# A change to a kernel

A Trainium2 kernel in Tile for eight cores. Each change is traced through the code before it is run; then its result is given, and at the end why.

## The inputs

From the reference program:

~~~python
D_MODEL = 1024
BATCH = 1
SEQ = 1024
DEPTH = 1
DEC_BATCH = 1
DEC_SEQ = 1024
PAST_LEN = 128
F_WIDTH = D_MODEL
F_GROUPS = 4
F_GROUP_DIM = F_WIDTH // F_GROUPS
H_WIDTH = D_MODEL
H_ORDER = 2
N_DIR = 2
SHORT_CONV = 3
FILT_EMB = 33
FILT_BANDS = (FILT_EMB - 1) // 2
FILT_HIDDEN = 64
N_BRANCH = 2
RMS_EPS = 1e-6
DECAY_TARGET = 1e-2
FAST_DECAY_PCT = 0.3
SLOW_DECAY_PCT = 1.5
PROJ_COLS = 2 * F_WIDTH + (H_ORDER + 1) * H_WIDTH + H_WIDTH + N_BRANCH * D_MODEL
kernel_name = "fourier_hyena_gated_encoder"
_drawn_inputs = setup_float32
def setup_float32(seed: int = 0) -> dict:
    key = jax.random.key(0)
    ks = jax.random.split(key, 20)
    f32 = jnp.float32
    nrm = lambda k, shape, s: jax.random.normal(k, shape, f32) * s
    base_decay = jnp.abs(jnp.linspace(math.log(DECAY_TARGET) / FAST_DECAY_PCT,
                                      math.log(DECAY_TARGET) / SLOW_DECAY_PCT,
                                      H_WIDTH, dtype=f32))
    decay = jnp.broadcast_to(base_decay, (DEPTH, N_DIR, H_ORDER, H_WIDTH))
    decay = decay + nrm(ks[11], (DEPTH, N_DIR, H_ORDER, H_WIDTH), 0.1)
    return {
        "x_prompt": nrm(ks[0], (BATCH, SEQ, D_MODEL), 1.0),
        "x_sample": nrm(ks[1], (DEC_BATCH, DEC_SEQ, D_MODEL), 1.0),
        "g_pre": 1.0 + nrm(ks[2], (DEPTH, D_MODEL), 0.02),
        "w_in": nrm(ks[3], (DEPTH, D_MODEL, PROJ_COLS), D_MODEL ** -0.5),
        "w_short": nrm(ks[4], (DEPTH, SHORT_CONV, 3 * H_WIDTH), SHORT_CONV ** -0.5),
        "filt_w1": nrm(ks[5], (DEPTH, FILT_EMB, FILT_HIDDEN), FILT_EMB ** -0.5),
        "filt_b1": nrm(ks[6], (DEPTH, FILT_HIDDEN), 0.1),
        "filt_freq1": 1.0 + nrm(ks[7], (DEPTH, FILT_HIDDEN), 0.05),
        "filt_w2": nrm(ks[8], (DEPTH, FILT_HIDDEN, FILT_HIDDEN), FILT_HIDDEN ** -0.5),
        "filt_b2": nrm(ks[9], (DEPTH, FILT_HIDDEN), 0.1),
        "filt_freq2": 1.0 + nrm(ks[10], (DEPTH, FILT_HIDDEN), 0.05),
        "filt_w3": nrm(ks[12], (DEPTH, FILT_HIDDEN, N_DIR * H_ORDER * H_WIDTH),
                       FILT_HIDDEN ** -0.5),
        "filt_decay": decay,
        "hyena_d": nrm(ks[13], (DEPTH, H_ORDER, H_WIDTH), 0.1),
        "w_fourier_out": nrm(ks[14], (DEPTH, F_WIDTH, D_MODEL), F_WIDTH ** -0.5),
        "w_hyena_out": nrm(ks[15], (DEPTH, H_WIDTH, D_MODEL), H_WIDTH ** -0.5),
        "b_merge": nrm(ks[16], (DEPTH, N_BRANCH * D_MODEL), 0.01),
        "w_out": nrm(ks[17], (DEPTH, D_MODEL, D_MODEL), D_MODEL ** -0.5),
        "g_post": 1.0 + nrm(ks[18], (DEPTH, D_MODEL), 0.02),
    }
def setup_float32(seed=0):
    import zlib
    import numpy as np
    out = dict(_drawn_inputs(seed))
    spreads = {}
    factors = {'w_short': 4.295,
     'filt_w1': 6.69,
     'filt_b1': 8.0,
     'filt_freq1': 8.0,
     'filt_w2': 6.327,
     'filt_b2': 8.0,
     'filt_freq2': 8.0,
     'filt_w3': 6.168,
     'filt_decay': 8.0,
     'hyena_d': 3.872,
     'w_hyena_out': 4.272,
     'b_merge': 8.0,
     'g_post': 12.266,
     'w_fourier_out': 3.627}
    for name, (base, spread) in spreads.items():
        noise = np.random.default_rng([zlib.crc32(name.encode()), seed]).standard_normal(out[name].shape)
        drawn = base * np.exp(spread * noise) if base else spread * noise
        out[name] = __import__('jax').numpy.asarray(drawn.astype(out[name].dtype))
    for name, factor in factors.items():
        out[name] = (out[name] * factor).astype(out[name].dtype)
    return out
def setup_inputs():
    return {k: jnp.asarray(v).astype(jnp.bfloat16) for k, v in setup_float32(0).items()}
~~~

## The kernel

This version passes the check below. Parts that the changes do not touch are left out, as marked.

~~~python
import math
from contextlib import ExitStack
import ml_dtypes
import numpy as np
import concourse.bass as bass
from concourse import mybir
from concourse.kernels.custom_comms.mesh import tile_mesh_alltoall_device
from concourse.libnrt import CoreAddress, get_dma_mask_from_physical
from concourse.replica_groups import logical_to_physical_core_id
BF = mybir.dt.bfloat16
F32 = mybir.dt.float32
U16 = mybir.dt.uint16
ALU = mybir.AluOpType
ACTF = mybir.ActivationFunctionType
GROUPS = [list(range(8))]
NP_BF = ml_dtypes.bfloat16
L = 1024
MAGIC = float(1.5 * 2**23)
def input_shard_spec():
    rows = (None, ("core_a", "core_b", "hbm"), None)
    return {"x_prompt": rows, "x_sample": rows}
def _tiles(a):
    return a.reshape(-1, 128, a.shape[1]).transpose(1, 0, 2).reshape(128, -1)
def _constants():
# ... lines 25 to 35 left out
    FC = np.cos(w0 * np.outer(n + 0.5, k))
    FS = np.sin(w0 * np.outer(n + 0.5, k))
# ... lines 38 to 40 left out
    IC = (FC * w).T
    IS = (FS * w).T
# ... lines 43 to 56 left out
    for half in range(2):
        kk = half * 64 + np.arange(64)
        pd = 2 * math.pi * (np.outer(m, kk) % 256) / 256
        cd = np.concatenate([np.cos(pd) / 16, np.sin(pd) / 16], axis=1)
        if half == 0:
            cd[:, 64] = np.cos(math.pi * m) / 16
        ch = np.concatenate([kk, [128 + 64 * half], 256 - kk[:0:-1]])
        pos = {x: i for i, x in enumerate(ch)}
        pm = np.zeros((128, 128))
        sc, sn = np.zeros((128, 128)), np.zeros((128, 128))
        for i, x in enumerate(ch):
# ... lines 68 to 73 left out
            if x > 0:
                sn[64 + f, i] = -1.0 if x < 128 else 1.0
        sg = np.where(np.arange(128) < (65 if half == 0 else 64), 1.0, -1.0)[:, None]
        four.append(np.concatenate([_tiles(cd), pm, sc, sn, sg], axis=1))
    c["four"] = np.stack(four)
# ... lines 79 to 85 left out
    def feat(pos):
        bands = np.linspace(np.float32(1e-4), np.float32(15), 16, dtype=np.float32).astype(np.float64)
        ang = (2.0 * math.pi * pos / L)[:, None] * bands[None]
        z = np.concatenate([(pos / (L - 1))[:, None], np.cos(ang), -np.sin(ang)], axis=1)
        return z.T
    nn = np.concatenate([np.arange(-1, 257), np.arange(511, 769)]).astype(np.float64)
# ... lines 92 to 101 left out
def _gather_to_rank0(tc, cc, every, mine, sems):
    n = len(sems)
    w = mine.shape[1] // n
    for arm in tc.SwitchCoreId([mybir.EngineType.Pool], n=256):
# ... lines 106 to 109 left out
        for j, sem in enumerate(sems):
            sl = slice(j * w, j * w + w)
            if rank == 0:
                cc.wait_inc(sem, sum(m.bit_count() for m in masks[1:]), acquire=[every[:, 1:8, sl]])
            else:
                cc.remote_dma(every[:, rank, sl], mine[:, sl], remote_sem=sem, pid=dst.pnc, routing_id=dst.rid, dma_engine_mask=masks[rank])
def kernel(tc, ins, outs):
    nc = tc.nc
    C = {k: nc.inline_tensor(v, name="const_" + k) for k, v in _constants().items()}
    w_in = ins["w_in"][0]
    w_in3 = w_in.rearrange("(k p) c -> p k c", p=128)
    xs = (ins["x_prompt"][0], ins["x_sample"][0])
    V = nc.vector
    TT = nc.vector.tensor_tensor
    with ExitStack() as es:
        P = lambda name, bufs=1: es.enter_context(tc.sbuf_pool(name=name, bufs=bufs))
        one = P("one")
# ... lines 127 to 129 left out
        c4 = P("c4", 6)
        c2 = P("c2", 6)
        f2 = P("f2", 3)
        s2 = P("s2", 8)
        work = P("work", 2)
        ps = es.enter_context(tc.psum_pool(name="ps", bufs=3))
        pf = es.enter_context(tc.psum_pool(name="pf", bufs=3))
        pt = es.enter_context(tc.psum_pool(name="pt", bufs=2))
        def psum():
            return ps.tile([128, 512], F32, name="acc")
        def psumf():
            return pf.tile([128, 512], F32, name="accf")
        def psumt():
            return pt.tile([128, 1024], BF, name="tacc")
        def big(name):
            return b8.tile([128, 4096], BF, name=name, tag="b8")
        def wt(name):
            return b4.tile([128, 8, 256], BF, name=name, tag="b4")
        dma = nc.sync.dma_start
        dma2 = nc.scalar.dma_start
        dma3 = nc.gpsimd.dma_start
        EN = mybir.EngineType
        HEAD = tc.manual_schedule(engines={EN.PE, EN.DVE, EN.Activation, EN.SP, EN.Pool})
        HEAD.__enter__()
        ones = one.tile([128, 128], BF, name="ones")
        V.memset(ones[:], 1.0)
        warm = one.tile([1, 2], F32, name="warm")
        V.memset(warm[:], 0.0)
        xown = [f2.tile([128, 1024], BF, name=f"xown{s}", tag="f2") for s in range(2)]
        misc = one.tile([128, 134], BF, name="misc")
        grow = f2.tile([1, 1024], BF, name="grow", tag="mir", bufs=1)
        arow = f2.tile([1, 512], BF, name="arow", tag="fy", bufs=1)
        z2 = c4.tile([66, 516], F32, name="z2", tag="c4")
        w1b = one.tile([66, 128], BF, name="w1b")
        w2b = one.tile([128, 64], BF, name="w2b")
        frow = f2.tile([1, 513], BF, name="frow", tag="fd", bufs=1)[:, 0:512].rearrange("p (i a b) -> p i a b", i=4, a=2)
        w3 = [one.tile([128, 4, 128], BF, name=f"w3{h}") for h in range(2)]
        tt = one.tile([128, 20], F32, name="tt")
        ad = one.tile([128, 4, 128], BF, name="ad")
        ident = misc[:, 6:134]
        onesf = one.tile([128, 128], F32, name="onesf")
        nhalf = one.tile([128, 1], F32, name="nhalf")
        hid = one.tile([128, 643], BF, name="hid")
        V.memset(w1b[:], 0.0)
        w2f = one.tile([128, 128], F32, name="w2f")
        V.memset(w2f[:], 0.0)
        V.memset(nhalf[:], -0.5)
        V.memset(onesf[:], 1.0)
        for h in range(2):
            V.memset(w3[h][64 - 64 * h : 128 - 64 * h], 0.0)
        V.memset(hid[:, 516:643], 0.0)
        dma(out=xown[0][:], in_=xs[0])
        dma2(out=misc[:], in_=C["misc"][:, :])
        dma(out=xown[1][:], in_=xs[1])
        nc.scalar.activation(warm[:], warm[:], ACTF.Silu)
        dma2(out=grow[:], in_=ins["g_pre"][0:1, :])
        dma2(out=z2[:], in_=C["z2"][:, :])
        for h in range(2):
            dma3(out=w1b[33 * h : 33 * h + 33, 64 * h : 64 * h + 64], in_=ins["filt_w1"][0])
        dma2(out=frow[:, 1], in_=ins["filt_b1"][0:1].unsqueeze(1).to_broadcast([1, 2, 64]))
        for i, nm in ((0, "filt_freq1"), (2, "filt_b2")):
            dma3(out=frow[:, i], in_=ins[nm][0:1].unsqueeze(1).to_broadcast([1, 2, 64]))
        pid = nc.partition_id()
        half = pid % 2
        wsec = one.tile([128, 5, 8, 128], BF, name="wsec")
        COLS = (2048, 3072, 4096, 5120)
        def load_sec(e):
            dma(out=wsec[:, e], in_=w_in3[:, :, bass.ds(COLS[e] + pid * 128, 128)])
        for h in range(2):
            dma(
                out=w3[h][64 * h : 64 * h + 64],
                in_=ins["filt_w3"][0].rearrange("k (f c) -> k f c", c=1024)[:, :, bass.ds(pid * 128, 128)],
            )
        load_sec(0)
        dcy = ins["filt_decay"][0].rearrange("a b c -> (a b) c")[:, bass.ds(pid * 128, 128)]
        dma(out=arow[:].rearrange("p (f c) -> p f c", f=4), in_=dcy.unsqueeze(0))
        dma(out=frow[:, 3], in_=ins["filt_freq2"][0:1].unsqueeze(1).to_broadcast([1, 2, 64]))
        dma(out=w2b[:], in_=ins["filt_w2"][0:1].to_broadcast([2, 64, 64]))
        dma(out=tt[:], in_=C["tt"][:, :])
        wsh = one.tile([128, 3, 3], BF, name="wsh")
        def spin(n, acc):
            for i in range(n):
                nc.tensor.matmul(acc[:, 0:128], ones[:], ones[:], start=(i == 0), stop=(i == n - 1))
        spin(20, psumf())
        own = [one.tile([128, 8, 128], BF, name=f"own{s}") for s in range(2)]
        xnT = [b16.tile([128, 8, 8, 128], BF, name=f"xnT{s}", tag="b16") for s in range(2)]
        xga, xgb = (c2.tile([128, 4, 128], F32, name=nm, tag="c2") for nm in ("xga", "xgb"))
        xg1 = c4.tile([128, 8, 128], F32, name="xg1", tag="c4")
        f4 = [one.tile([128, 2], F32, name=f"f4{i}") for i in range(2)]
        w1f = one.tile([66, 128], F32, name="w1f")
        gT = one.tile([128, 8], F32, name="gT")
        ss = [work.tile([128, 1], F32, name="ss") for s in range(2)]
        tps = [psumt() for s in range(2)]
        tp3 = [t[:].rearrange("p (k t) -> p k t", k=8) for t in tps]
        rstd = [work.tile([128, 1], F32, name="rstd") for s in range(2)]
        diag = [work.tile([128, 128], F32, name="diag") for s in range(2)]
        def turn(s):
            for kk in range(8):
                nc.tensor.transpose(tps[s][:, kk * 128 : kk * 128 + 128], xown[s][:, kk * 128 : kk * 128 + 128], ident)
        def power(s):
            V.tensor_scalar(ss[s][:], ss[s][:], 1e-6, None, ALU.add)
            nc.gpsimd.tensor_tensor(rstd[s][:], ss[s][:], nhalf[:], ALU.pow)
        def factor(s):
            V.tensor_scalar(diag[s][:], ident, rstd[s][:], None, ALU.mult)
            bc = psumf()
            nc.tensor.matmul(bc[:, 0:128], onesf[:], diag[s][:], start=True, stop=True)
            return bc
        def lift(xg, s, k0):
            for kk in range(4):
                nc.scalar.activation(xg[:, kk], tp3[s][:, k0 + kk], ACTF.Copy, scale=gT[:, k0 + kk : k0 + kk + 1])
        def scale(s, bc, k0, xg):
            TT(own[s][:, k0 : k0 + 4], xg, bc[:, 0:128].unsqueeze(1).to_broadcast([128, 4, 128]), ALU.mult)
        def column(h):
            facc = psumf()
            for i in range(2):
                nc.tensor.matmul(facc[:, i : i + 1], frow[:, 2 * h + i].rearrange("p a b -> p (a b)"), ones[0:1, 0:1], start=True, stop=True)
            V.tensor_copy(f4[h][:], facc[:, 0:2])
            V.tensor_scalar(f4[h][:, h : h + 1], f4[h][:, h : h + 1], 1.0 / (2 * math.pi), None, ALU.mult)
        for s in range(2):
            junk = s2.tile([128, 1024], BF, name="junk", tag="s2")
            nc.scalar.activation(junk[:], xown[s][:], ACTF.Square, scale=1.0 / 32, accum_out=ss[s][:])
        nc.scalar.copy(w1f[:], w1b[:])
        turn(0)
        gacc = psumf()
        for kk in range(8):
            nc.tensor.matmul(gacc[:, kk : kk + 1], grow[:, kk * 128 : kk * 128 + 128], ones[0:1, 0:1], start=True, stop=True)
        power(0)
        V.tensor_copy(gT[:], gacc[:, 0:8])
        spin(8, psumf())
        bc0 = factor(0)
        TT(xga[:], tp3[0][:, 0:4], gT[:, 0:4].unsqueeze(2).to_broadcast([128, 4, 128]), ALU.mult)
        lift(xgb, 0, 4)
        turn(1)
        lift(xg1, 1, 0)
        lift(xg1[:, 4:8], 1, 4)
        h1 = c4.tile([128, 516], F32, name="h1", tag="c4")
        SC = 6.2831850
        def layer(w, x):
            ps_ = [psum() for b in range(2)]
            for b in range(2):
                nc.tensor.matmul(ps_[b][:, :258], w[:], x[:, 258 * b : 258 * b + 258], start=True, stop=True)
            return ps_
        def wave(ps_, f, f0, out):
            us = [c2.tile([128, 258], F32, name="u", tag="c2") for b in range(2)]
            rnd = [c2.tile([128, 258], F32, name="rnd", tag="c2") for b in range(2)]
            for b in range(2):
                V.tensor_scalar(us[b][:], ps_[b][:, :258], f, f0, ALU.add, ALU.mult)
            for b in range(2):
                V.tensor_scalar(rnd[b][:], us[b][:], MAGIC, MAGIC, ALU.add, ALU.subtract)
            for b in range(2):
                TT(us[b][:], us[b][:], rnd[b][:], ALU.subtract)
                nc.scalar.activation(out[:, 258 * b : 258 * b + 258], us[b][:], ACTF.Sin, scale=SC)
        power(1)
        scale(0, bc0, 0, xga[:])
        column(0)
        l1 = layer(w1f, z2)
        bc1 = factor(1)
        scale(0, bc0, 4, xgb[:])
        for h in range(2):
            nc.scalar.copy(w2f[64 * h : 64 * h + 64, 64 * h : 64 * h + 64], w2b[64 * h : 64 * h + 64])
        wave(l1, f4[0][:, 1:2], f4[0][:, 0:1], h1)
        aacc = psumf()
        nc.tensor.matmul(aacc[:], ones[0:1, :], arow[:], start=True, stop=True)
        nc.scalar.activation(ad[:].rearrange("p f c -> p (f c)"), aacc[:], ACTF.Abs)
        column(1)
        scale(1, bc1, 0, xg1[:, 0:4])
        V.tensor_copy(wsec[0:1, 1, 0, 0:1], own[1][0:1, 3, 0:1])
        spin(24, psum())
        l2 = layer(w2f, h1)
        wave(l2, f4[1][:, 0:1], f4[1][:, 1:2], hid)
        scale(1, bc1, 4, xg1[:, 4:8])
        for rows, c0 in ((slice(0, 64), 0), (slice(64, 128), 259), (slice(0, 64), 258), (slice(64, 128), 1)):
            V.memset(hid[rows, c0 : c0 + 1], 0.0)
        ttx = one.tile([128, 20], F32, name="ttx")
        V.scalar_tensor_tensor(ttx[:], hid[:, 496:516], 0.0, tt[:], ALU.mult, ALU.add)
        kb = c4.tile([128, 4, 2, 256], BF, name="kb", tag="c4")
        fcs = one.tile([128, 2, 2, 512], BF, name="fcs")
        ics = one.tile([128, 2, 4, 256], BF, name="ics")
        dcol = one.tile([128, 2], BF, name="dcol")
        bm = one.tile([128, 16], BF, name="bm")
        for ap in (wsec[0:1, 2, 0, 0:1], wsec[0:1, 3, 0, 0:1], kb[0:1, 0, 0, 0:1], fcs[0:1, 0, 0, 0:1], ics[0:1, 0, 0, 0:1], bm[0:1, 0:1], dcol[0:1, 0:1], wsh[0:1, 0, 0:1]):
            V.tensor_copy(ap, own[1][0:1, 7, 0:1])
        HEAD.__exit__(None, None, None)
        load_sec(1)
        PARTS = ((0, 0, 4), (0, 4, 8), (1, 0, 8))
        with tc.collective(replica_groups=GROUPS, shared_outs=[xnT[0][:], xnT[1][:]], sems=3) as cc:
            for (s, k0, k1), sem in zip(PARTS, cc.sems):
                cc.remote_dma_broadcast_einops(
                    xnT[s][:].rearrange("p r k t -> p r (k t)")[:, :, k0 * 128 : k1 * 128],
                    own[s][:, k0:k1].rearrange("p k t -> p (k t)"),
                    remote_sem=sem,
                    repeat="R p f -> S p R f",
                )
            for (s, k0, k1), sem in zip(PARTS, cc.sems):
                cc.wait_inc(sem, 16, acquire=[xnT[s][:, :, k0:k1]])
        with nc.allow_non_contiguous_dma(reason="small"):
            dma(out=wsh[:], in_=ins["w_short"][0].rearrange("k (s c) -> c k s", c=1024)[bass.ds(pid * 128, 128)])
            dma(out=dcol[:], in_=ins["hyena_d"][0].rearrange("o c -> c o")[bass.ds(pid * 128, 128)])
        dma(out=kb[:].rearrange("p a b c -> p (a b c)"), in_=C["kb"][:, :])
        load_sec(2)
        load_sec(3)
        dma(out=fcs[:].rearrange("p a b c -> p (a b c)"), in_=C["fcs"][:, :])
        dma(out=ics[:].rearrange("p a b c -> p (a b c)"), in_=C["ics"][:, :])
        with nc.allow_non_contiguous_dma(reason="small"):
            dma(out=bm[:], in_=ins["b_merge"][0].rearrange("(k p) -> p k", p=128))
        def inproj(sec, s, hf):
            acc = pre.pop((sec, s, hf), None)
            k0 = 4 if acc else 0
            acc = acc or psumf()
            for kk in range(k0, 8):
                mm_ = nc.tensor.matmul(acc[:], wsec[:, sec, kk], xnT[s][:, 4 * hf : 4 * hf + 4, kk], start=(kk == 0), stop=(kk == 7))
                first_mm.setdefault((sec, s, hf), mm_)
            return acc
        pps, first_mm, pre, hts = {}, {}, {}, []
        def prefill(sec, hf):
            acc = pre[sec, 0, hf] = psumf()
            for kk in range(4):
                nc.tensor.matmul(acc[:], wsec[:, sec, kk], xnT[0][:, 4 * hf : 4 * hf + 4, kk], start=(kk == 0), stop=False)
        def hv_steps(sec, s, after=None):
            pp = f2.tile([128, 1026], BF, name="pp", tag="pp", bufs=3)
            nc.gpsimd.memset(pp[:, 0:1], 0.0)
            nc.gpsimd.memset(pp[:, 1025:1026], 0.0)
            pps[sec, s] = pp
            for hf in range(2):
                acc = inproj(sec, s, hf)
                with tc.issue_after(hts[after[hf]].ins) if after and after[hf] else ExitStack():
                    (V.tensor_copy if sec < 2 and s == 0 else nc.scalar.copy)(pp[:, 1 + hf * 512 : 513 + hf * 512], acc[:])
                yield
        def hv_in(sec, s):
            for _ in hv_steps(sec, s):
                pass
        def hv(sec, s):
            if (sec, s) not in pps:
                hv_in(sec, s)
            pp = pps[sec, s]
            t1 = s2.tile([128, 1024], BF, name=f"hv{sec}{s}", tag="s2")
            nc.scalar.activation(t1[:], pp[:, 1:1025], ACTF.Copy, scale=wshf[:, 1, sec : sec + 1])
            for tap, o in ((0, 0), (2, 2)):
                a0 = f2.tile([128, 1024], BF, name="a0", tag="f2")
                V.tensor_scalar(a0[:], pp[:, o : o + 1024], wshf[:, tap, sec : sec + 1], None, ALU.mult)
                TT(t1[:], t1[:], a0[:], ALU.add)
            return t1
        def gate_in(s):
            hgs = f2.tile([128, 1024], BF, name="hgs", tag="hgs", bufs=2)
            for hf in range(2):
                acc = inproj(3, s, hf)
                nc.scalar.activation(hgs[:, hf * 512 : hf * 512 + 512], acc[:], ACTF.Silu)
            return hgs
        hold = ExitStack()
        w3f = [t[:].rearrange("p f c -> p (f c)") for t in w3]
        adf = ad[:].rearrange("p f c -> p (f c)")
        asc, desc = 0, 1
        VAR = ((asc, 0, 1), (asc, 1, 0), (desc, 0, 259), (desc, 1, 260), (asc, 0, 259), (asc, 1, 258), (desc, 0, 1), (desc, 1, 2))
        Hb = big("H")
        H = Hb[:].rearrange("p (v i c) -> p v i c", v=8, i=2)
        def steps():
            for sec in range(2):
                yield from hv_steps(sec, 0, ((None, 1), (2, 4))[sec])
        v0 = steps()
        PEONLY = tc.manual_schedule(engines={mybir.EngineType.PE})
# ... lines 390 to 393 left out
        for v in range(8):
            rows, d_, c0 = VAR[v]
            ev = work.tile([128, 2, 256], BF, name="ev", bufs=3)
            pp = psum()
            for i in range(2):
                evx = nc.scalar.activation(ev[:, i], adf[:, d_ * 256 : d_ * 256 + 256], ACTF.Exp, scale=ttx[:, v * 2 + i : v * 2 + i + 1])
                nc.tensor.matmul(
                    pp[:, i * 256 : i * 256 + 256], hid[:, c0 + 128 * i : c0 + 128 * i + 128], w3f[rows][:, d_ * 256 : d_ * 256 + 256], start=True, stop=True
# ... lines 402 to 404 left out
            for _ in range({2: 2, 4: 1}.get(v, 0)):
                next(v0, None)
        PEONLY.__exit__(None, None, None)
        e5 = c2.tile([1, 4, 256], BF, name="e5", tag="c2")
        h5 = c2.tile([1, 4, 256], BF, name="h5", tag="c2")
        hold.enter_context(tc.issue_after(evx.ins))
        for b in range(2):
            p5 = psum()
            for d_ in range(2):
                v = 2 * b + d_
                nc.scalar.activation(e5[:, v], adf[0:1, d_ * 256 : d_ * 256 + 256], ACTF.Exp, scale=ttx[0:1, 16 + v : 17 + v])
                o = (257, 256, 515, 514)[v]
                nc.tensor.matmul(p5[:, d_ * 256 : d_ * 256 + 256], hid[:, o : o + 128], w3f[asc][:, d_ * 256 : d_ * 256 + 256], start=True, stop=True)
# ... lines 418 to 420 left out
        h5a = c2.tile([128, 4, 256], BF, name="h5a", tag="c2")
        nc.gpsimd.memset(h5a[:], 0.0)
        V.tensor_single_scalar(h5a[0:1].bitcast(U16), h5[:].bitcast(U16), 0x7FFF, ALU.bitwise_and)
        habs = [c4.tile([128, 2048], BF, name=f"habs{i}", tag="c4") for i in range(2)]
        for i in range(2):
            ab_ = nc.scalar.activation(habs[i][:], Hb[:, i * 2048 : i * 2048 + 2048], ACTF.Abs)
        hold.enter_context(tc.issue_after(ab_.ins))
        h0 = gate_in(0)
        hold.close()
# ... lines 430 to 432 left out
        for o in range(2):
            for i in range(16):
                nc.tensor.matmul(pn[:, o : o + 1], habs[i // 8][:, (i % 8) * 256 + o * 128 : (i % 8) * 256 + o * 128 + 128], ones[:, 0:1], start=(i == 0), stop=False)
            for v in range(4):
                pn_last = nc.tensor.matmul(pn[:, o : o + 1], h5a[:, v, o * 128 : o * 128 + 128], ones[:, 0:1], start=False, stop=(v == 3))
        with tc.issue_after(pn_last.ins):
            next(nxt)
        wfv = wt("wfv")
        wfT = wt("wfT")[:].rearrange("p (a b) c -> p a (b c)", a=2)
        dma(out=wfv[:], in_=w_in3[:, :, bass.ds((pid // 2) * 256, 256)])
        four = one.tile([128, 641], BF, name="four")
        dma(out=four[:], in_=C["four"][bass.ds(half, 1)].rearrange("o p f -> (o p) f"))
        cd = four[:, 0:256].rearrange("p (k c) -> p k c", k=2)
        perm, sel = four[:, 256:384], four[:, 384:640]
        dma(out=wsec[:, 4, :, 0:64], in_=w_in3[:, :, bass.ds(1024 + (pid // 2) * 256 + half * 64, 64)])
        dma(out=wsec[:, 4, :, 65:128], in_=w_in3[:, :, bass.ds(1024 + (pid // 2) * 256 + 129 + 64 * ((pid + 1) % 2), 63)])
        with nc.allow_non_contiguous_dma(reason="one column"):
            dma(out=wsec[:, 4, :, 64:65], in_=w_in3[:, :, bass.ds(1024 + (pid // 2) * 256 + 128 + half * 64, 1)])
        ft = wt("ft")[:].rearrange("p (a m i) l -> p a m i l", a=2, m=2)
        dma(out=ft.rearrange("p a m i l -> p (a m i l)"), in_=C["ft"][:, :])
        hold.enter_context(tc.issue_after(first_mm[1, 1, 1].ins))
        for cti in range(2):
            tp = psumt()
            for kk in range(8):
                nc.tensor.transpose(tp[:, kk * 128 : kk * 128 + 128], wfv[:, kk, cti * 128 : cti * 128 + 128], ident)
            nc.scalar.copy(wfT[:, cti], tp[:])
        wab = one.tile([128, 8, 128], BF, name="wab")
        for kk in range(0, 8, 4):
            acc = psumf()
            for b in range(4):
                for cti in range(2):
                    nc.tensor.matmul(acc[:, b * 128 : b * 128 + 128], wfT[:, cti, (kk + b) * 128 : (kk + b) * 128 + 128], cd[:, cti], start=(cti == 0), stop=(cti == 1))
            nc.scalar.copy(wab[:, kk : kk + 4], acc[:].rearrange("p (a b) -> p a b", a=4))
        hold.close()
        rn = one.tile([128, 2], F32, name="rn")
        dn = one.tile([128, 2], BF, name="dn")
        dnr = one.tile([1, 256], BF, name="dnr")
        wshf = one.tile([128, 3, 3], F32, name="wshf")
        with tc.issue_after(taps.ins):
            V.tensor_copy(wshf[:], wsh[:])
        PAIRS = (
# ... lines 474 to 477 left out
        Q = []
        for kn in range(3):
            (a, b), (xa, xb) = PAIRS[kn]
            F = c4.tile([128, 2, 2, 512], BF, name="F", tag="c4")
            f_ = lambda x: x.rearrange("p v i c -> p v (i c)")
            TT(F[:, 0], f_(a), f_(b), ALU.add)
            TT(F[:, 1], f_(a), f_(b), ALU.subtract)
            q_ = c4.tile([128, 4, 512], BF, name="Qk", tag="c4")
            TT(q_[:, 0:2], F[:, :, 0], F[:, :, 1], ALU.add)
            TT(q_[:, 2:4], F[:, :, 0], F[:, :, 1], ALU.subtract)
            TT(q_[0:1, 3, 0:256], h5[:, xa], h5[:, xb], ALU.add)
            TT(q_[0:1, 1, 0:256], h5[:, xa], h5[:, xb], ALU.subtract)
            if kn:
                TT(q_[:], q_[:], Q[0][:], ALU.subtract)
            Q.append(q_)
        Qm = one.tile([128, 3, 256], BF, name="Qm")
        for kn in range(3):
            nc.gpsimd.tensor_copy(Qm[:, kn], Q[kn][:, 0, 0:256])
        for kn in range(3):
            nc.gpsimd.tensor_tensor(Qm[0:1, kn], Qm[0:1, kn], Q[kn][0:1, 3, 0:256], ALU.subtract)
            nc.gpsimd.tensor_tensor(Q[kn][0:1, 0, 0:256], Q[kn][0:1, 0, 0:256], Q[kn][0:1, 3, 0:256], ALU.add)
        K0 = one.tile([128, 2, 2, 4, 128], BF, name="K0")
        KD = one.tile([128, 2, 2, 4, 2, 128], BF, name="KD")
        K0B = one.tile([1, 2, 128], BF, name="K0B")
        KDB = one.tile([1, 2, 2, 128], BF, name="KDB")
        def spectrum(kn, m):
            for par in range(2):
# ... lines 505 to 507 left out
                for b in range(2):
                    for i in range(2):
                        nc.tensor.matmul(
                            pk[:, b * 256 : b * 256 + 256],
                            kb[:, mat, i, b * 128 : b * 128 + 128],
                            Qm[:, kn] if mat == i == 0 and b else Q[kn][:, qi, i * 256 : i * 256 + 256],
                            start=(i == 0),
                            stop=(i == 1),
                        )
                src = pk[:].rearrange("p (q o c) -> p o q c", q=2, o=2)
                for o in range(2):
                    dst = K0[:, o, m, 2 * par : 2 * par + 2] if kn == 0 else KD[:, o, m, 2 * par : 2 * par + 2, kn - 1]
                    nc.scalar.copy(dst, src[:, o])
            if m == 0:
                pk = psum()
                for i in range(2):
                    nc.tensor.matmul(pk[:, 0:256], misc[:, 0:128], Q[kn][:, 0, i * 256 : i * 256 + 256], start=(i == 0), stop=(i == 1))
                nc.scalar.copy(K0B[:] if kn == 0 else KDB[:, :, kn - 1], pk[0:1, :256].rearrange("p (o c) -> p o c", o=2))
        for kn in range(3):
            spectrum(kn, 1)
# ... lines 528 to 530 left out
        for o in range(2):
            nc.tensor.matmul(pd[:, o * 128 : o * 128 + 128], dn[:, o : o + 1].to_broadcast([128, 128]), ident, start=True, stop=True)
        nc.scalar.copy(dnr[:], pd[0:1, 0:256])
        for kn in range(3):
            rw = Q[kn][0:1, 0:3:2, 0:256]
            TT(rw, rw, dnr[:].unsqueeze(1).to_broadcast([1, 2, 256]), ALU.subtract if kn else ALU.add)
            TT(Qm[0:1, kn], Qm[0:1, kn], dnr[:], ALU.subtract if kn else ALU.add)
            spectrum(kn, 0)
        blk = lambda t: t[:].rearrange("p (b t) -> p b t", b=2)
        marks, gate_src = [], []
        def forward(o, s, hi, lo, copy=nc.scalar.copy):
            eo = c2.tile([128, 2, 2, 256], BF, name="eo", tag="c2")
            TT(eo[:, 0], hi, lo, ALU.add)
            marks.append(TT(eo[:, 1], hi, lo, ALU.subtract))
            if o == 1:
# ... lines 546 to 552 left out
            eoT = c2.tile([128, 1024], BF, name="eoT", tag="c2")
            copy(eoT[:], tp[:])
            U = c4.tile([128, 2, 4, 2, 128], BF, name="U", tag="c4")
# ... lines 556 to 565 left out
        def multiply(o, U):
            Us = c2.tile([128, 2, 4, 128], BF, name="Us", tag="c2")
            TT(Us[:], U[:, :, :, 0], U[:, :, :, 1], ALU.add)
            A = c4.tile([128, 2, 4, 2, 128], BF, name="A", tag="c4")
            B = c4.tile([128, 2, 4, 2, 128], BF, name="B", tag="c4")
# ... lines 571 to 573 left out
            a_ = c2.tile([128, 2, 4, 128], BF, name="a_", tag="c2")
            b_ = c2.tile([128, 2, 4, 128], BF, name="b_", tag="c2")
# ... lines 576 to 578 left out
            TT(a_[:, 0], a_[:, 0], a_[:, 1], ALU.subtract)
            TT(a_[:, 1], b_[:, 0], b_[:, 1], ALU.add)
            Y = A
            TT(Y[:, 0], A[:, 0], A[:, 1], ALU.subtract)
            TT(Y[:, 1], B[:, 0], B[:, 1], ALU.add)
            for m in range(2):
                TT(Y[:, m], Y[:, m], a_[:, m].unsqueeze(2).to_broadcast([128, 4, 2, 128]), ALU.add)
            return Y
        def inverse(o, Y):
            EO = c2.tile([128, 2, 2, 256], BF, name="EO", tag="c2")
            for b in range(2):
                acc = psum()
                for m in range(2):
                    for i in range(4):
                        nc.tensor.matmul(acc[:, m * 256 : m * 256 + 256], Y[:, m, i, b], ics[:, m, i], start=(i == 0), stop=(i == 3))
                nc.scalar.activation(EO[:, b], acc[:].rearrange("p (m j) -> p m j", m=2), ACTF.Copy, scale=rn[:, o : o + 1])
            yy = c2.tile([128, 2, 2, 256], BF, name="yy", tag="c2")
            TT(yy[:, 0], EO[:, :, 0], EO[:, :, 1], ALU.add)
            TT(yy[:, 1], EO[:, :, 0], EO[:, :, 1], ALU.subtract)
            return yy
        def first(s):
            v_ = blk(vt[s])
            return forward(0, s, v_[:, :, 256:512], v_[:, :, 255::-1], V.tensor_copy)
        def middle(s, Y):
            yy = inverse(0, Y)
            g_ = blk(x1[s])
            zz = work.tile([128, 2, 2, 256], BF, name="zz", bufs=1)
            TT(zz[:, 0], yy[:, 0], g_[:, :, 256:512], ALU.mult)
            TT(zz[:, 1], yy[:, 1], g_[:, :, 255::-1], ALU.mult)
            return forward(1, s, zz[:, 0], zz[:, 1])
# ... lines 609 to 611 left out
        sg = one.tile([128, 1], F32, name="sg")
        nsg = one.tile([128, 1], F32, name="nsg")
        with tc.issue_after(marks[1].ins):
            V.tensor_copy(sg[:], four[:, 640:641])
            V.tensor_scalar(nsg[:], four[:, 640:641], -1.0, None, ALU.mult)
        x2 = []
        zhT = [one.tile([128, 8, 128], BF, name=f"zhT{s}") for s in range(2)]
        def gated(s, hgs):
            x_ = hv(2, s)
            TT(x_[:], x_[:], hgs[:], ALU.mult)
            x2.append(x_)
        def last(s, Y):
            yy = inverse(1, Y)
            zh = x2[s]
            g_ = blk(zh)
            TT(g_[:, :, 256:512], yy[:, 0], g_[:, :, 256:512], ALU.mult)
            TT(g_[:, :, 0:256], yy[:, 1, :, ::-1], g_[:, :, 0:256], ALU.mult)
            tile_mesh_alltoall_device(tc, zhT[s][:], zh[:].rearrange("p (r t) -> p r t", r=8), replica_groups=GROUPS)
        zfT = [one.tile([128, 8, 128], BF, name=f"zfT{s}") for s in range(2)]
        def fourier(s):
            ab = [psumf(), psumf()]
            for hf in range(2):
                for kk in range(8):
                    nc.tensor.matmul(ab[hf][:], wab[:, kk], xnT[s][:, 4 * hf : 4 * hf + 4, kk], start=(kk == 0), stop=(kk == 7))
            fd = f2.tile([128, 513], BF, name="fd", tag="fd", bufs=1)
            mir = f2.tile([128, 512], F32, name="mir", tag="mir", bufs=1)
            nc.scalar.copy(mir[:], ab[1][:])
            V.scalar_tensor_tensor(fd[:, 1:512], mir[:, 511:0:-1], sg[:], ab[0][:, 1:512], ALU.mult, ALU.add)
            V.tensor_copy(fd[:, 0:1], ab[0][:, 0:1])
            V.tensor_copy(fd[:, 512:513], mir[:, 0:1])
            ff = f2.tile([128, 2, 256], BF, name="ff", tag="fy", bufs=1)
            for a, sc_ in enumerate((sg, nsg)):
                V.scalar_tensor_tensor(ff[:, a], fd[:, 512:256:-1], sc_[:], fd[:, 0:256], ALU.mult, ALU.add)
            yield
            LCS = f2.tile([128, 4, 256], BF, name="LCS", tag="LCS", bufs=1)
            for i in range(0, 4, 2):
                acc = psumf()
                for b in range(2):
                    nc.tensor.matmul(acc[:, b * 256 : b * 256 + 256], ff[:, i // 2, b * 128 : b * 128 + 128], sel, start=True, stop=True)
                nc.scalar.copy(LCS[:, i : i + 2], acc[:].rearrange("p (a b) -> p a b", a=2))
            acc = pt.tile([128, 512], F32, name="tacc")
            nc.tensor.matmul(acc[:, 0:256], fd[:, 256:384], sel, start=True, stop=True)
            nc.scalar.copy(LCS[0:1, 0:4:2, 128:256], acc[0:1, 0:256].rearrange("p (a b) -> p a b", a=2))
            yield
            acc = psumf()
            for a in range(2):
                for i in range(2):
                    for m in range(2):
                        nc.tensor.matmul(acc[:, a * 256 : a * 256 + 256], LCS[:, 2 * a + i, m * 128 : m * 128 + 128], ft[:, a, m, i], start=(i + m == 0), stop=(i + m == 2))
            fy = f2.tile([128, 512], BF, name="fy", tag="fy", bufs=1)
            nc.scalar.copy(fy[:].rearrange("p (l a) -> p a l", a=2), acc[:].rearrange("p (a l) -> p a l", a=2))
            acm = psumf()
            for i in range(2):
                nc.tensor.matmul(acm[:, 0:1], LCS[:, i, 0:128], misc[:, 1 + i : 2 + i], start=(i == 0), stop=False)
            nc.tensor.matmul(acm[:, 0:1], LCS[:, 0, 128:256], misc[:, 5:6], start=False, stop=True)
            fym = work.tile([128, 1], F32, name="fym")
            nc.scalar.copy(fym[:], acm[:, 0:1])
            yield
            fgs = s2.tile([128, 1024], BF, name=f"zf{s}", tag="s2")
            for hf in range(2):
                ac2 = psumf()
                for kk in range(8):
                    nc.tensor.matmul(ac2[:], wsec[:, 4, kk], xnT[s][:, 4 * hf : 4 * hf + 4, kk], start=(kk == 0), stop=(kk == 7))
                nc.scalar.activation(fgs[:, hf * 512 : hf * 512 + 512], ac2[:], ACTF.Silu)
            acp = psumf()
            nc.tensor.matmul(acp[:, 0:511], perm, fy[:, 1:512], start=True, stop=True)
            zf = fgs
            TT(zf[:, 0:512], fy[:], fgs[:, 0:512], ALU.mult)
            V.tensor_scalar(zf[:, 512:513], fgs[:, 512:513], fym[:], None, ALU.mult)
            TT(zf[:, 513:1024], acp[:, 510::-1], fgs[:, 513:1024], ALU.mult)
            tile_mesh_alltoall_device(tc, zfT[s][:], zf[:].rearrange("p (r t) -> p r t", r=8), replica_groups=GROUPS)
            yield
        bmh = one.tile([128, 16], F32, name="bmh")
        gtb = []
        def merge_gates():
            gtb.append(big("gt")[:].rearrange("p (g s c) -> p g s c", g=16, s=2))
            gt = gtb[0]
            with tc.issue_after(marks[1].ins):
                V.tensor_scalar(bmh[:], bm[:], 0.5, None, ALU.mult)
            for j in range(8):
                wm = wt(f"wm{j}")
                dma(out=wm[:], in_=w_in3[:, :, 6144 + j * 256 : 6400 + j * 256])
                acc = psumf()
                for b in range(2):
                    for s in range(2):
                        for kk in range(8):
                            c0 = b * 256 + s * 128
                            nc.tensor.matmul(acc[:, c0 : c0 + 128], wm[:, kk, b * 128 : b * 128 + 128], own[s][:, kk], start=(kk == 0), stop=(kk == 7))
                for b in range(2):
                    g = 2 * j + b
                    nc.scalar.activation(gt[:, g].rearrange("p s c -> p (s c)"), acc[:, b * 256 : b * 256 + 256], ACTF.Tanh, scale=0.5, bias=bmh[:, g : g + 1])
                yield
        mg = merge_gates()
# ... lines 705 to 731 left out
        who = [wt(f"who{j}") if j < 3 else c4.tile([128, 8, 256], BF, name="who3", tag="c4") for j in range(4)]
        wo = [c4.tile([128, 2, 1024], BF, name=f"wo{j}", tag="c4") for j in range(4)]
# ... lines 734 to 750 left out
        gpost = one.tile([128, 1024], BF, name="gpost", tag="gbc")
        V.tensor_copy(gpost[0:1, 0:1], gate_src[0])
        dma(out=gpost[:], in_=ins["g_post"][0:1, :].to_broadcast([128, 1024]))
        every = [xnT[s][:].rearrange("p r k t -> p r (k t)") for s in range(2)]
        with tc.collective(replica_groups=GROUPS, shared_outs=every, sems=9) as cc:
            passed = cc.remote_sem_update_broadcast(cc.sems[8]).ins
            cc.wait_inc(cc.sems[8], passed.remote_sem_inc(), acquire=every)
            mfs = [s2.tile([128, 8, 128], BF, name=f"mf{s}", tag="s2") for s in range(2)]
            def waves(s, g):
                acc = psumf()
                for b in range(4):
                    o = (b % 2) * 128
                    for R in range(8):
                        nc.tensor.matmul(acc[:, b * 128 : b * 128 + 128], wfo[2 * g + b // 2][:, R, o : o + 128], zfT[s][:, R], start=(R == 0), stop=(R == 7))
                V.scalar_tensor_tensor(mfs[s][:, 4 * g : 4 * g + 4], gt[:, 4 * g : 4 * g + 4, s], 1.0, acc[:].rearrange("p (a b) -> p a b", a=4), ALU.add, ALU.mult)
            sl_ = lambda hf: slice(hf * 512, hf * 512 + 512)
            def hyena(s, g):
                mm = c2.tile([128, 4, 128], BF, name=f"mm{s}{g}", tag="c2")
                acc = psumf()
                for b in range(4):
                    for R in range(8):
                        o = (b % 2) * 128
                        nc.tensor.matmul(acc[:, b * 128 : b * 128 + 128], who[2 * g + b // 2][:, R, o : o + 128], zhT[s][:, R], start=(R == 0), stop=(R == 7))
                V.scalar_tensor_tensor(mm[:], gt[:, 8 + 4 * g : 12 + 4 * g, s], 1.0, acc[:].rearrange("p (a b) -> p a b", a=4), ALU.add, ALU.mult)
                TT(mm[:], mm[:], mfs[s][:, 4 * g : 4 * g + 4], ALU.add)
                return mm
            def project(s, mm):
                xr = f2.tile([128, 1024], BF, name="xr", tag="f2")
                dma(out=xr[:], in_=xs[s])
                og = [f2.tile([128, 512], F32, name="og", tag=t, bufs=1) for t in ("mir", "LCS")]
                ssq = work.tile([128, 3], F32, name="ssq")
                accs = [psumf(), psumf(), psum()]
                CP = ((0, 0, 512), (1, 0, 256), (2, 256, 512))
# ... lines 784 to 787 left out
                for p, (hf, a, b) in enumerate(CP):
                    junk = f2.tile([128, 512], BF, name="junk2", tag="f2")
# ... lines 790 to 793 left out
                rs = work.tile([128, 1], F32, name="rs")
# ... lines 795 to 797 left out
            def finish(s, og, rs, xr):
                res = f2.tile([128, 1024], BF, name="res", tag="f2")
                for q in range(4):
                    sl = slice(q * 256, q * 256 + 256)
                    V.scalar_tensor_tensor(res[:, sl], og[q // 2][:, q % 2 * 256 : q % 2 * 256 + 256], rs[:], xr[:, sl], ALU.mult, ALU.add)
                _gather_to_rank0(tc, cc, every[s], res[:], cc.sems[4 * s : 4 * s + 4])
                dma(out=outs[s][0, 0:128], in_=res[:])
                ov = outs[s][0].rearrange("(r p) f -> p r f", p=128)
                for q in range(4):
                    sl = slice(q * 256, q * 256 + 256)
                    dma(out=ov[:, 1:8, sl], in_=every[s][:, 1:8, sl])
            TAIL = tc.manual_schedule(engines={EN.PE, EN.DVE})
# ... lines 810 to 820 left out
~~~

## The check

Each version is built for the chip and then run in the instruction-level simulator with its race detector on. The run must end, and the outputs must be finite and agree with the reference within bounds. A version can fail by a data race, a semaphore race, a deadlock, NaN or inf, wrong values, a read of memory that it has not written, or a refusal by the build. The simulator fills memory that was never written with NaN and refuses most reads of bytes that still belong to an earlier tile. Tile gives a tile its slot at its first write; tiles of one tag take their slots in the order in which the code first writes them, while other ready work may be reordered; a deadlock over slots is found when the kernel is built. The race detector takes semaphore waits and drains, with what follows from them, as order. Queue order serves between TensorE's matmuls and transposes, except in the row-tile case below; on another engine it does not order a compute instruction's write after an earlier compute instruction's read, whatever the distance. It also counts as data races, when nothing orders them, two engines on one PSUM bank and 32-partition quadrant, reads included; two matmuls from different row tiles of one tiling mode into one bank and quadrant; and two Pool instructions in which different Q7 cores both read or both write the same 16 partitions, the cores being counted from each operand's start partition. A wait on an engine's compute instruction covers its earlier compute instructions. Most reads of SBUF or PSUM bytes last written under another tensor's name are refused, padding included.

## Change 1, to the kernel above

~~~diff
--- before.py
+++ after.py
@@ -195,11 +195,6 @@
         COLS = (2048, 3072, 4096, 5120)
         def load_sec(e):
             dma(out=wsec[:, e], in_=w_in3[:, :, bass.ds(COLS[e] + pid * 128, 128)])
-        for h in range(2):
-            dma(
-                out=w3[h][64 * h : 64 * h + 64],
-                in_=ins["filt_w3"][0].rearrange("k (f c) -> k f c", c=1024)[:, :, bass.ds(pid * 128, 128)],
-            )
         load_sec(0)
         dcy = ins["filt_decay"][0].rearrange("a b c -> (a b) c")[:, bass.ds(pid * 128, 128)]
         dma(out=arow[:].rearrange("p (f c) -> p f c", f=4), in_=dcy.unsqueeze(0))
@@ -213,12 +208,11 @@
         spin(20, psumf())
         own = [one.tile([128, 8, 128], BF, name=f"own{s}") for s in range(2)]
         xnT = [b16.tile([128, 8, 8, 128], BF, name=f"xnT{s}", tag="b16") for s in range(2)]
-        xga, xgb = (c2.tile([128, 4, 128], F32, name=nm, tag="c2") for nm in ("xga", "xgb"))
         xg1 = c4.tile([128, 8, 128], F32, name="xg1", tag="c4")
         f4 = [one.tile([128, 2], F32, name=f"f4{i}") for i in range(2)]
         w1f = one.tile([66, 128], F32, name="w1f")
         gT = one.tile([128, 8], F32, name="gT")
-        ss = [work.tile([128, 1], F32, name="ss") for s in range(2)]
+        ss = [one.tile([128, 1], F32, name=f"ss{s}") for s in range(3)]
         tps = [psumt() for s in range(2)]
         tp3 = [t[:].rearrange("p (k t) -> p k t", k=8) for t in tps]
         rstd = [work.tile([128, 1], F32, name="rstd") for s in range(2)]
@@ -227,27 +221,31 @@
             for kk in range(8):
                 nc.tensor.transpose(tps[s][:, kk * 128 : kk * 128 + 128], xown[s][:, kk * 128 : kk * 128 + 128], ident)
         def power(s):
-            V.tensor_scalar(ss[s][:], ss[s][:], 1e-6, None, ALU.add)
+            if s == 0:
+                V.scalar_tensor_tensor(ss[0][:], ss[0][:], 1e-6, ss[2][:], ALU.add, ALU.add)
+            else:
+                V.tensor_scalar(ss[s][:], ss[s][:], 1e-6, None, ALU.add)
             nc.gpsimd.tensor_tensor(rstd[s][:], ss[s][:], nhalf[:], ALU.pow)
         def factor(s):
             V.tensor_scalar(diag[s][:], ident, rstd[s][:], None, ALU.mult)
             bc = psumf()
             nc.tensor.matmul(bc[:, 0:128], onesf[:], diag[s][:], start=True, stop=True)
             return bc
-        def lift(xg, s, k0):
-            for kk in range(4):
-                nc.scalar.activation(xg[:, kk], tp3[s][:, k0 + kk], ACTF.Copy, scale=gT[:, k0 + kk : k0 + kk + 1])
-        def scale(s, bc, k0, xg):
-            TT(own[s][:, k0 : k0 + 4], xg, bc[:, 0:128].unsqueeze(1).to_broadcast([128, 4, 128]), ALU.mult)
+        def scale0(k0):
+            for kk in range(k0, k0 + 4):
+                V.scalar_tensor_tensor(own[0][:, kk], tp3[0][:, kk], gT[:, kk : kk + 1], bc0[:, 0:128], ALU.mult, ALU.mult)
+        def scale1(k0):
+            TT(own[1][:, k0 : k0 + 4], xg1[:, k0 : k0 + 4], bc1[:, 0:128].unsqueeze(1).to_broadcast([128, 4, 128]), ALU.mult)
         def column(h):
             facc = psumf()
             for i in range(2):
                 nc.tensor.matmul(facc[:, i : i + 1], frow[:, 2 * h + i].rearrange("p a b -> p (a b)"), ones[0:1, 0:1], start=True, stop=True)
             V.tensor_copy(f4[h][:], facc[:, 0:2])
             V.tensor_scalar(f4[h][:, h : h + 1], f4[h][:, h : h + 1], 1.0 / (2 * math.pi), None, ALU.mult)
-        for s in range(2):
-            junk = s2.tile([128, 1024], BF, name="junk", tag="s2")
-            nc.scalar.activation(junk[:], xown[s][:], ACTF.Square, scale=1.0 / 32, accum_out=ss[s][:])
+        junk = [s2.tile([128, 1024], BF, name="junk", tag="s2") for s in range(3)]
+        nc.scalar.activation(junk[0][:, 0:512], xown[0][:, 0:512], ACTF.Square, scale=1.0 / 32, accum_out=ss[0][:])
+        V.scalar_tensor_tensor(junk[2][:, 512:1024], xown[0][:, 512:1024], 1.0 / 1024, xown[0][:, 512:1024], ALU.mult, ALU.mult, accum_out=ss[2][:])
+        nc.scalar.activation(junk[1][:], xown[1][:], ACTF.Square, scale=1.0 / 32, accum_out=ss[1][:])
         nc.scalar.copy(w1f[:], w1b[:])
         turn(0)
         gacc = psumf()
@@ -255,13 +253,12 @@
             nc.tensor.matmul(gacc[:, kk : kk + 1], grow[:, kk * 128 : kk * 128 + 128], ones[0:1, 0:1], start=True, stop=True)
         power(0)
         V.tensor_copy(gT[:], gacc[:, 0:8])
-        spin(8, psumf())
+        spin(3, psumf())
         bc0 = factor(0)
-        TT(xga[:], tp3[0][:, 0:4], gT[:, 0:4].unsqueeze(2).to_broadcast([128, 4, 128]), ALU.mult)
-        lift(xgb, 0, 4)
+        scale0(0)
         turn(1)
-        lift(xg1, 1, 0)
-        lift(xg1[:, 4:8], 1, 4)
+        for kk in range(8):
+            nc.scalar.activation(xg1[:, kk], tp3[1][:, kk], ACTF.Copy, scale=gT[:, kk : kk + 1])
         h1 = c4.tile([128, 516], F32, name="h1", tag="c4")
         SC = 6.2831850
         def layer(w, x):
@@ -280,11 +277,12 @@
                 TT(us[b][:], us[b][:], rnd[b][:], ALU.subtract)
                 nc.scalar.activation(out[:, 258 * b : 258 * b + 258], us[b][:], ACTF.Sin, scale=SC)
         power(1)
-        scale(0, bc0, 0, xga[:])
         column(0)
         l1 = layer(w1f, z2)
         bc1 = factor(1)
-        scale(0, bc0, 4, xgb[:])
+        scale0(4)
+        for h in range(2):
+            V.tensor_copy(w3[h][64 * h : 64 * h + 1, 0, 0:1], own[0][64 * h : 64 * h + 1, 7, 0:1])
         for h in range(2):
             nc.scalar.copy(w2f[64 * h : 64 * h + 64, 64 * h : 64 * h + 64], w2b[64 * h : 64 * h + 64])
         wave(l1, f4[0][:, 1:2], f4[0][:, 0:1], h1)
@@ -292,12 +290,12 @@
         nc.tensor.matmul(aacc[:], ones[0:1, :], arow[:], start=True, stop=True)
         nc.scalar.activation(ad[:].rearrange("p f c -> p (f c)"), aacc[:], ACTF.Abs)
         column(1)
-        scale(1, bc1, 0, xg1[:, 0:4])
+        scale1(0)
         V.tensor_copy(wsec[0:1, 1, 0, 0:1], own[1][0:1, 3, 0:1])
         spin(24, psum())
         l2 = layer(w2f, h1)
         wave(l2, f4[1][:, 0:1], f4[1][:, 1:2], hid)
-        scale(1, bc1, 4, xg1[:, 4:8])
+        scale1(4)
         for rows, c0 in ((slice(0, 64), 0), (slice(64, 128), 259), (slice(0, 64), 258), (slice(64, 128), 1)):
             V.memset(hid[rows, c0 : c0 + 1], 0.0)
         ttx = one.tile([128, 20], F32, name="ttx")
@@ -310,6 +308,11 @@
         for ap in (wsec[0:1, 2, 0, 0:1], wsec[0:1, 3, 0, 0:1], kb[0:1, 0, 0, 0:1], fcs[0:1, 0, 0, 0:1], ics[0:1, 0, 0, 0:1], bm[0:1, 0:1], dcol[0:1, 0:1], wsh[0:1, 0, 0:1]):
             V.tensor_copy(ap, own[1][0:1, 7, 0:1])
         HEAD.__exit__(None, None, None)
+        for h in range(2):
+            dma(
+                out=w3[h][64 * h : 64 * h + 64],
+                in_=ins["filt_w3"][0].rearrange("k (f c) -> k f c", c=1024)[:, :, bass.ds(pid * 128, 128)],
+            )
         load_sec(1)
         PARTS = ((0, 0, 4), (0, 4, 8), (1, 0, 8))
         with tc.collective(replica_groups=GROUPS, shared_outs=[xnT[0][:], xnT[1][:]], sems=3) as cc:
~~~

### Trace

1. The diff, in order.
 - The `w3` DMA loop leaves the head and reappears after `HEAD.__exit__`, before `load_sec(1)`.
 - The `xga, xgb` tiles (tag `c2`) go. `ss` moves from `work` to three named tiles in `one`.
 - `power(0)` becomes a `scalar_tensor_tensor` adding 1e-6 and `ss[2]`.
 - `lift` and `scale` go. `scale0` multiplies `tp3[0]`, `gT` and `bc0` into `own[0]`; `scale1` handles `own[1]` from `xg1`.
 - The square sum of `xown[0]` is split: ACT takes columns 0:512 and DVE 512:1024. There are three `junk` tiles in tag `s2`.
 - `spin(8)` becomes `spin(3)`. The `xg1` fill is one loop of eight.
 - Two `V.tensor_copy` marks write one element of each `w3[h]` from `own[0]`.

2. Does the moved `w3` load still land before its reader? The head zeroes the other half with `V.memset(w3[h][64 - 64 * h : 128 - 64 * h], 0.0)`. For h=0 that is rows 64:128 and the DMA fills 0:64; for h=1 it is the reverse. The first printed reader is the matmul on `w3f[rows]` in the `for v in range(8)` loop, later in the code than the DMA. Tile draws the read-after-write edge, so all 128 rows are written by then.

3. Do the marks collide with that DMA? `w3[h][64 * h : 64 * h + 1, 0, 0:1]` is row 0 or row 64, and its source `own[0][64 * h : 64 * h + 1, 7, 0:1]` starts on the same partition. `scale0(4)` writes `own[0][:, 7]` just before. The DMA overwrites the marked element and Tile orders it after the mark. The edge makes the load wait for `own[0]` and leaves no wrong value.

4. Sum of squares. ACT computes (x/32)² over 512 columns into `ss[0]`; DVE computes (x/1024)·x over the other 512 into `ss[2]`. If the DVE accumulator output sums, as ACT's does, the total is the same mean square as before. For this instruction form the Trainium skill does not state the accumulator's reduction, so that point stays a small doubt. `power(0)` then forms ss[0] + 1e-6 + ss[2], with both tensors in SBUF under their own names and written earlier.

5. `s2` slots. First writes come in the order `junk[0]`, `junk[2]`, `junk[1]`: three tiles in eight slots, none reused in the head. Only written halves matter, since nobody reads `junk`. `c2` loses two tiles and gains none, so `us` and `rnd` find slots more easily.

6. `pf` slots, bufs 3: the first writes come in the order spin, `gacc`, the second spin, `bc0`, `column(0)`, `bc1`, `aacc`. `aacc` needs a released slot, that of `column(0)` or that of `bc0`; the last reader of `bc0` is `scale0(4)`. On DVE that stands after `factor(1)`'s `diag` and before the first `wave`; on PE the `aacc` matmul follows `bc1`. `scale0(4)` depends on `bc0`, `gT` and `tps[0]`, all finished. No cycle arises.

7. PSUM banks. A `tacc` tile is 1024 × 2 = 2048 bytes, one bank. While DVE runs `scale0(0)` on `tps[0]`, PE runs `turn(1)` into `tps[1]`, another bank. ACT no longer reads `tps[0]` at all, and it reads `tp3[1]` only after `turn(1)`. No two engines share a bank unordered.

8. The operands of `scale0`. The line is `V.scalar_tensor_tensor(own[0][:, kk], tp3[0][:, kk], gT[:, kk : kk + 1], bc0[:, 0:128], ALU.mult, ALU.mult)`. First tensor input: `tp3[0]` is a view of `tps[0]`, from `psumt()`, so PSUM. Second: `bc0` is returned by `factor(0)`, whose `bc = psumf()`, so PSUM as well. `gT` is a [128, 1] fp32 pointer scalar in SBUF, which does not count as a tensor input. Are two PSUM tensors legal?

9. The Trainium skill's page on PSUM says that a VectorE instruction may take at most one tensor input from PSUM, and that with two the second is read as zeros with no error reported. The old code met the rule: `xga` was first copied to SBUF by a multiply with `gT`, `xgb` by ACT, and `scale` then read one SBUF and one PSUM input. `scale1` keeps that, since `xg1` is SBUF. `fourier` also copies `ab[1]` into `mir` before combining it with `ab[0]`.

10. Running it: for kk = 0, `own[0][:, 0]` = (x·g)·0 = 0, where x·g·rstd is wanted. kk = 3, 4 and 7 go the same way, so all 1024 features of prompt stream s=0 become zero. `own[0]` is broadcast into `xnT[0]`, so projections of that stream are zero on every core, and `merge_gates` sees only its bias. Silu(0) = 0 and zero-valued gates give a zero branch output; with the printed `RMS_EPS` guard, whose use sits in left-out lines of `project`, the result would likely stay finite. Output 0 would then lose its computed part and differ widely, while output 1 uses `scale1` and is right.

11. Remaining places. `scale0` and `scale1` close over `bc0` and `bc1`, both assigned before the calls. The `xg1` loop writes all eight chunks before `scale1(0)` and `scale1(4)` read them. `spin(3)` still opens with start at i=0 and closes at i=2. Growth in `one` is a few small tiles and needs no sum.

12. Weighing. Ordering, slots and data movement all close. The two-PSUM operand pair in `scale0` is present on every schedule. By the page's wording it gives silent zeros, which points to wrong values; a builder that tests this rule would refuse instead, and one that models neither would let it through. The forecast is finite but wrong numbers in the prompt output.

Verdict before the run: it gives wrong values (chance of passing: 22 in 100).

### Result

The version was refused by the build.

~~~text
AssertionError: scalar_tensor_tensor: in0 and in1 cannot both be in PSUM; an instruction reads at most one non-scalar input from PSUM (copy one to SBUF first)
~~~

## Trying a fix

Steps 8 and 9 found it: in the message `in0` is `tp3[0][:, kk]` and `in1` is `bc0[:, 0:128]`, both PSUM, in `scale0`. One needs an SBUF copy; `bc0` is the smaller, 128 columns, and one copy serves all eight multiplies.

~~~diff
--- before.py
+++ after.py
@@ -255,5 +255,7 @@
         V.tensor_copy(gT[:], gacc[:, 0:8])
         spin(3, psumf())
-        bc0 = factor(0)
+        bc0p = factor(0)
+        bc0 = c2.tile([128, 128], F32, name="bc0", tag="c2")
+        V.tensor_copy(bc0[:], bc0p[:, 0:128])
         scale0(0)
         turn(1)
~~~

`scale0` then reads PSUM `tp3[0]` and SBUF `bc0`, in fp32 and with unchanged values. The copy stands on DVE before `scale0(0)`. It takes one `c2` slot where `xga` and `xgb` took two, and `scale0(4)` ends its use before the first `wave`, so no slot cycle and no added space. What remains is a fault the refusal hid, mainly the reduction behind `accum_out=ss[2][:]`, or the growth of `one` by the `ss` tiles. Chance of passing: 84 in 100.

The patched version passed the check.

The run confirms for the simulator that the SBUF copy makes `scale0` legal and that no second fault shows within the bounds; the patched version was not run on a chip. It cures the fault and keeps the fused multiplies. It gives up the removal of all staging for stream 0: one DVE copy stands before `scale0(0)`. The copy could also go on ACT, or `tp3[0]` could be staged instead.

## Why change 1 failed

The deciding rule is that a VectorE instruction reads at most one non-scalar input from PSUM; the message states it, and the Trainium skill's page on PSUM gives the same limit. `scale0(0)` with kk = 0 already breaks it. Before the change, staging in `xga` and `xgb` protected these lines: each multiply in `scale` read one SBUF tensor and one PSUM tensor.

On a chip. The build refuses this version, so no program exists and nothing reaches a chip.

The trace in hindsight. Steps 8 and 9 reached the cause. Steps 10 and 12 went wrong on the outcome: "By the page's wording it gives silent zeros, which points to wrong values". That took the builder to let the operand pair through, although step 12 itself names a refusal as the alternative. `psumt()` and `psumf()` fix both memories when the instruction is created, so the pair is visible at build time. The printed code shows that much; that the builder tests for it is shown only by the message. Step 10's numbers were not run.

Step 6's order around `scale0(4)` has no bearing on the refusal. Step 4's doubt about the accumulator is answered for the simulator, within the check's bounds: the patched version keeps the `accum_out=ss[2][:]` line unchanged and passes.

To carry over. When a fusion removes an SBUF staging tile, trace each tensor input of the new VectorE instruction to its pool. If two non-scalar inputs come from PSUM, forecast a refusal by the build.
